# A change to a kernel

A Trainium2 kernel in Tile. Each change is traced through the code before it is run; then its result is given, and at the end why.

## The inputs

From the reference program:

~~~python
D_MODEL = 1024
BATCH = 1
SEQ = 1024
DEPTH = 2
N_MIXERS = 2
A_HEADS = 8
A_HEAD_DIM = 128
A_WIDTH = A_HEADS * A_HEAD_DIM
A_KV_LATENT = 256
IDX_HEADS = 8
IDX_DIM = 64
TOPK_MAX = 256
Q_BLOCK = 128
A_IN_COLS = A_WIDTH + A_KV_LATENT + IDX_HEADS * IDX_DIM + IDX_DIM + IDX_HEADS + A_WIDTH
B_HEADS = 4
B_WIDTH = 2 * D_MODEL
B_V_DIM = B_WIDTH // B_HEADS
B_QK_DIM = B_V_DIM // 2
B_QK_COLS = 2 * B_HEADS * B_QK_DIM
CONV_WIDTH = 4
CHUNK = 64
B_IN_COLS = B_QK_COLS + B_WIDTH + 2 * B_HEADS + B_WIDTH + B_WIDTH
N_A_LAYERS = (DEPTH + 1) // 2
N_B_LAYERS = DEPTH // 2
DEEPNORM_ALPHA = (2 * DEPTH) ** 0.25
DEEPNORM_BETA = (8 * DEPTH) ** -0.25
NORM_EPS = 1e-5
kernel_name = "dsa_mlstm_interleaved_deepnorm"
_drawn_inputs = setup_inputs
def setup_inputs(seed: int = 0) -> dict:
    key = jax.random.key(seed)
    ks = jax.random.split(key, 20)
    f32 = jnp.float32
    def nrm(k, shape, scale):
        return jax.random.normal(k, shape, f32) * scale
    nA, nB = N_A_LAYERS, N_B_LAYERS
    return {
        "x": nrm(ks[0], (BATCH, SEQ, D_MODEL), 1.0),
        "a_w_in": nrm(ks[1], (nA, D_MODEL, A_IN_COLS), D_MODEL ** -0.5),
        "a_kv_norm_g": 1.0 + nrm(ks[2], (nA, A_KV_LATENT), 0.02),
        "a_w_uk": nrm(ks[3], (nA, A_HEADS, A_HEAD_DIM, A_KV_LATENT), A_KV_LATENT ** -0.5),
        "a_w_uv": nrm(ks[4], (nA, A_HEADS, A_KV_LATENT, A_HEAD_DIM), A_KV_LATENT ** -0.5),
        "a_w_out": nrm(ks[5], (nA, A_WIDTH, D_MODEL), A_WIDTH ** -0.5 * DEEPNORM_BETA),
        "a_ln_g": 1.0 + nrm(ks[6], (nA, D_MODEL), 0.02),
        "a_ln_b": nrm(ks[7], (nA, D_MODEL), 0.02),
        "b_w_in": nrm(ks[8], (nB, D_MODEL, B_IN_COLS), D_MODEL ** -0.5),
        "b_i_bias": nrm(ks[9], (nB, B_HEADS), 0.1),
        "b_f_bias": jnp.linspace(3.0, 6.0, B_HEADS, dtype=f32)[None, :] + nrm(ks[10], (nB, B_HEADS), 0.1),
        "b_conv_w": nrm(ks[11], (nB, CONV_WIDTH, B_QK_COLS), CONV_WIDTH ** -0.5),
        "b_conv_b": nrm(ks[12], (nB, B_QK_COLS), 0.02),
        "b_head_norm_g": 1.0 + nrm(ks[13], (nB, B_HEADS, B_V_DIM), 0.02),
        "b_w_out": nrm(ks[14], (nB, B_WIDTH, D_MODEL), B_WIDTH ** -0.5 * DEEPNORM_BETA),
        "b_ln_g": 1.0 + nrm(ks[15], (nB, D_MODEL), 0.02),
        "b_ln_b": nrm(ks[16], (nB, D_MODEL), 0.02),
    }
def setup_inputs(seed=0):
    import zlib
    import numpy as np
    out = dict(_drawn_inputs(seed))
    spreads = {}
    factors = {'a_kv_norm_g': 8.0,
     'a_ln_g': 2.698,
     'b_i_bias': 200.0,
     'b_conv_b': 47.271,
     'b_head_norm_g': 85.546,
     'b_ln_g': 23.449,
     'b_ln_b': 23.425,
     'a_ln_b': 3.792}
    for name, (base, spread) in spreads.items():
        noise = np.random.default_rng([zlib.crc32(name.encode()), seed]).standard_normal(out[name].shape)
        drawn = base * np.exp(spread * noise) if base else spread * noise
        out[name] = __import__('jax').numpy.asarray(drawn.astype(out[name].dtype))
    for name, factor in factors.items():
        out[name] = (out[name] * factor).astype(out[name].dtype)
    return out
~~~

## The kernel

This version passes the check below. Parts that the changes do not touch are left out, as marked.

~~~python
from contextlib import ExitStack
import numpy as np
import concourse.bacc as bacc
import concourse.bass as bass
import concourse.tile as tile
from concourse import mybir
from concourse._compat import with_exitstack
from concourse.masks import make_identity
F32 = mybir.dt.float32
F32R = mybir.dt.float32r
BF16 = mybir.dt.bfloat16
I32 = mybir.dt.int32
AF = mybir.ActivationFunctionType
OP = mybir.AluOpType
T, D = 1024, 1024
NB = 8
EPS = 1e-5
ALPHA = float(4 ** 0.25)
KTOP = 256
A_H, A_HD, A_C = 8, 128, 256
I_H, I_D = 8, 64
B_H, B_QK, B_V = 4, 256, 512
BIG = 1e30
FILL = -1e38
@with_exitstack
def trunk(ctx, tc, I, out):
    nc = tc.nc
    PE, DVE, ACT, POOL, SP = nc.tensor, nc.vector, nc.scalar, nc.gpsimd, nc.sync
    consts = ctx.enter_context(tc.tile_pool(name="consts", bufs=1))
    dram = ctx.enter_context(tc.tile_pool(name="dram", bufs=1, space=bass.MemoryType.DRAM))
    ps = ctx.enter_context(tc.tile_pool(name="ps", bufs=1, space=bass.MemoryType.PSUM))
    xp = ctx.enter_context(tc.tile_pool(name="xp", bufs=16))
    wctx = ExitStack()
    wp = wctx.enter_context(tc.tile_pool(name="wp", bufs=3))
    def ps_a(name="pa"):
        return ps.tile([128, 512], F32, name=name, tag="a", bufs=4)
    def ps_y(name="py"):
        return ps.tile([128, 2, 512], F32, name=name, tag="y", bufs=2)
    def slab(name, dt=F32, shape=(128, 1024)):
        return xp.tile(list(shape), dt, name=name, tag="x", bufs=16)
    def f32(ap):
        return ap.bitcast(F32)
    def split_sb(src, h, l, eng=None):
        ACT.activation(h, src, AF.Copy)
        (eng or DVE).tensor_tensor(l, src, f32(h), op=OP.subtract)
    def mm3(o, sh, sl, mh, ml, start, stop):
        PE.matmul(o, lhsT=sh, rhs=mh, start=start, stop=False)
        PE.matmul(o, lhsT=sh, rhs=ml, start=False, stop=False)
        PE.matmul(o, lhsT=sl, rhs=mh, start=False, stop=stop)
    def load_w(src, shape, pool_l=False):
        st = wp.tile(list(shape), F32, name="w_st", tag="st", bufs=2)
        h = wp.tile(list(shape), F32R, name="w_h", tag="wh", bufs=3)
        l = wp.tile(list(shape), F32R, name="w_l", tag="wl", bufs=3)
        SP.dma_start(st[:], src)
        ACT.activation(h[:], st[:], AF.Copy)
        (POOL if pool_l else DVE).tensor_tensor(l[:], st[:], f32(h[:]), op=OP.subtract)
        return h, l
    ident = consts.tile([128, 128], F32, name="ident")
    make_identity(nc, ident)
    def rsqrt(x, n, pool, pre):
        t = pool.tile([128, n], I32, name=pre + "t", tag=pre + "t", bufs=2)
        y = pool.tile([128, n], F32, name=pre + "y", tag=pre + "y", bufs=2)
        u = pool.tile([128, n], F32, name=pre + "u", tag=pre + "u", bufs=2)
        DVE.tensor_scalar(t[:], x.bitcast(I32), 1, None, op0=OP.logical_shift_right)
        DVE.tensor_scalar(y[:].bitcast(I32), t[:], -1.0, 1597463007.0, op0=OP.mult, op1=OP.add)
        for i in range(3):
            DVE.tensor_tensor(u[:], y[:], y[:], op=OP.mult)
            DVE.scalar_tensor_tensor(u[:], u[:], -0.5, x, op0=OP.mult, op1=OP.mult)
            DVE.scalar_tensor_tensor(y[:], u[:], 1.5, y[:], op0=OP.add, op1=OP.mult)
        return y
    def rsqrt_act(x, pool, pre):
        y = pool.tile([128, 1], F32, name=pre + "y", tag=pre + "y", bufs=2)
        u = pool.tile([128, 1], F32, name=pre + "u", tag=pre + "u", bufs=2)
        ACT.activation(u[:], x, AF.Sqrt)
        DVE.reciprocal(y[:], u[:])
        DVE.tensor_tensor(u[:], y[:], y[:], op=OP.mult)
        DVE.scalar_tensor_tensor(u[:], u[:], -0.5, x, op0=OP.mult, op1=OP.mult)
        DVE.scalar_tensor_tensor(y[:], u[:], 1.5, y[:], op0=OP.add, op1=OP.mult)
        return y
    qctx = ExitStack()
    qp = qctx.enter_context(tc.tile_pool(name="qp", bufs=8, side="right"))
    actx = ExitStack()
    ap_ = actx.enter_context(tc.tile_pool(name="ap", bufs=1))
    z_dram = dram.tile([A_H, 128, 1024], F32, name="z_dram")
    xh_dram = dram.tile([NB, 128, 1024], F32, name="xh_dram")
    kv_g = consts.tile([128, 2], F32, name="kv_g")
# ... lines 87 to 90 left out
    def acc_view(c, hf, m):
        return yq[c][:m, hf, :] if c < 2 else aq[c - 2][hf][:m, :]
    zero = ap_.tile([128, 512], BF16, name="zero", tag="z", bufs=2)
# ... lines 94 to 96 left out
    for k in range(8):
        xs = ap_.tile([128, 1024], F32, name="xs", tag="p", bufs=4)
        st = wp.tile([128, 456], F32, name="w_st", tag="st", bufs=2)
        wh = wp.tile([128, 456], F32R, name="w_h", tag="wh", bufs=3)
        wl = wp.tile([128, 456], F32R, name="w_l", tag="wl", bufs=3)
# ... lines 102 to 117 left out
    def proj_T(src, pool_l=False):
        wh, wl = load_w(src, [128, 8, 128], pool_l)
        y = ps_y()
        for k in range(8):
            for hf in range(2):
                s = slice(hf * 512, hf * 512 + 512)
                mm3(y[:, hf, :], wh[:, k, :], wl[:, k, :], xh[k][:, s], xl[k][:, s], k == 0, k == 7)
        return y[:].rearrange("p a b -> p (a b)")
    qs = [qp.tile([128, 1024], F32R, name="qs", tag="q", bufs=8) for _ in range(8)]
    def stack_q(j, parts):
        for odd in range(2):
            q = qs[2 * j + odd]
            hp = slice(64, 128) if odd else slice(0, 64)
            lp = slice(0, 64) if odd else slice(64, 128)
            for src, t0, n in parts:
                o = slice(t0, t0 + n)
                ACT.activation(q[hp, o], src[hp], AF.Copy)
                DVE.tensor_tensor(q[lp, o], src[hp], f32(q[hp, o]), op=OP.subtract)
    KH = ap_.tile([128, 1024], F32R, name="KH", tag="c", bufs=4)
    KL = ap_.tile([128, 1024], F32R, name="KL", tag="c", bufs=4)
    wrow = ap_.tile([128, 1024], F32, name="wrow", tag="p", bufs=4)
# ... lines 139 to 152 left out
    wcol = consts.tile([128, 8, 8], F32, name="wcol")
# ... lines 154 to 157 left out
    nd = ap_.tile([128, 1024], F32, name="nd", tag="p", bufs=4)
    POOL.iota(nd[:], pattern=[[1, 1024]], base=-896, channel_multiplier=-1,
              allow_small_or_imprecise_dtypes=True)
    M = [ap_.tile([128, 128 * (b + 1)], F32, name=f"M{b}", tag=f"M{b}") for b in range(NB)]
# ... lines 162 to 166 left out
    def scores(b):
        n = 128 * (b + 1)
        nch = 1 if n <= 512 else 2
        w = n // nch
        for ch in range(nch):
            o = slice(ch * w, ch * w + w)
            for h in range(8):
                a = ps_a("sc")
                q = qs[h][:, b * 128:b * 128 + 128]
                PE.matmul(a[:, :w], lhsT=q, rhs=KH[:, o], start=True, stop=False)
                PE.matmul(a[:, :w], lhsT=q, rhs=KL[:, o], start=False, stop=True)
                if h % 2 == 0:
                    r2 = ap_.tile([128, 2, 512], F32, name="r", tag="z", bufs=2)
                r = r2[:, h % 2, :]
                ACT.activation(r[:, :w], a[:, :w], AF.Relu)
                if h == 0:
                    DVE.tensor_scalar(M[b][:, o], r[:, :w], wcol[:, b, h:h + 1], None, op0=OP.mult)
                else:
                    DVE.scalar_tensor_tensor(M[b][:, o], r[:, :w], wcol[:, b, h:h + 1], M[b][:, o],
                                             op0=OP.mult, op1=OP.add)
        POOL.affine_select(M[b][:, n - 128:n], M[b][:, n - 128:n], pattern=[[-1, 128]],
                           compare_op=OP.is_ge, fill=FILL, base=0, channel_multiplier=1)
    def z_unit(h):
        y = proj_T(I["w_z"][h], True)
        z = ap_.tile([128, 1024], F32, name="zs", tag="p", bufs=4)
        ACT.activation(z[:], y, AF.Silu)
        SP.dma_start(z_dram[h], z[:])
    sel_state = {}
    def sel_init(g, blocks, on_act):
        n = len(blocks)
        cand = ap_.tile([128, n], I32, name=f"cand{g}", tag=f"cand{g}")
        cnt = ap_.tile([128, n], F32, name=f"cnt{g}", tag=f"cnt{g}")
        t = ap_.tile([128, n], I32, name=f"selt{g}", tag=f"selt{g}")
        junk = ap_.tile([128, 1024], BF16, name="junk", tag="tl" if on_act else "th", bufs=4)
        POOL.memset(junk[:, 0:1], 0.0)
        DVE.memset(cand[:], 0)
        sel_state[g] = (blocks, on_act, cand, cnt, t, junk)
    def sel_step(g, bit):
        blocks, on_act, cand, cnt, t, junk = sel_state[g]
        for i, b in enumerate(blocks):
            j = junk[:, :128 * (b + 1)]
            if on_act:
# ... lines 209 to 227 left out
    def wide():
        return ap_.tile([128, 1024], F32, name="wide", tag="z", bufs=2)
    def sel_final(g):
# ... lines 231 to 233 left out
        gt = ap_.tile([128, n], F32, name=f"gt{g}", tag=f"cnt{g}")
        def count(thr, op):
            for i, b in enumerate(blocks):
                DVE.tensor_scalar(junk[:, :128 * (b + 1)], M[b][:], thr[:, i:i + 1], None,
                                  op0=op, op1=OP.add, accum_out=gt[:, i:i + 1])
        if on_act:
            nx = ap_.tile([128, n], F32, name=f"nx{g}", tag=f"nx{g}")
            pr = ap_.tile([128, n], I32, name=f"pr{g}", tag=f"pr{g}")
# ... lines 242 to 248 left out
        need = ap_.tile([128, n], F32, name=f"need{g}", tag=f"selt{g}")
        DVE.tensor_scalar(need[:], gt[:], -1.0, float(KTOP), op0=OP.mult, op1=OP.add)
        for i, b in enumerate(blocks):
            w = 128 * (b + 1)
            eq, pf = (wide()[:, :w] for _ in range(2))
# ... lines 254 to 261 left out
    ckss = ap_.tile([128, 8], F32, name="ckss", tag="ckss")
    def ckv_a():
        w = [load_w(I["w_ckv"][i], [128, 4, 256], True) for i in range(2)]
        for tp in range(4):
            if tp % 2 == 0:
                ckf.append(ap_.tile([128, 4, 256], F32, name="ckf", tag="z", bufs=2))
# ... lines 268 to 279 left out
    def ckv_b():
        nonlocal ckh, ckl
        ckh = [ap_.tile([128, 1024], F32R, name="ckh", tag="c", bufs=4) for _ in range(2)]
        ckl = [ap_.tile([128, 1024], F32R, name="ckl", tag="c", bufs=4) for _ in range(2)]
# ... lines 284 to 301 left out
    def q_unit(h):
        y = proj_T(I["w_q"][h], True)
        q[h] = qp.tile([128, 1024], F32, name="qf", tag="q", bufs=8)
        ACT.activation(q[h][:], y, AF.Copy, scale=float(A_HD ** -0.5 * 2.0 ** (h + 1)))
    kT, V, Vf, uw = {}, {}, {}, {}
    def load_u(p):
        uw[p] = load_w(I["w_ukv"][p], [128, 2, 2, 256])
# ... lines 309 to 322 left out
    def v_piece(p, i):
# ... lines 324 to 329 left out
        if i == 0:
            Vf[p] = ap_.tile([128, 4, 256], F32, name="vf", tag="z", bufs=2)
# ... lines 332 to 343 left out
    def q_split(h, eng=POOL):
        qh, ql = slab("qh", F32R), slab("ql", F32R)
        split_sb(q[h][:], qh[:], ql[:], eng)
        qsp[h] = (qh, ql)
    og = [None] * 8
    def z_load(h):
        og[h] = qp.tile([128, 1024], F32, name="og", tag="q", bufs=8)
        SP.dma_start(og[h][:], z_dram[h])
    PR = {}
    pcnt = []
    def soft(h, g):
# ... lines 355 to 357 left out
        P = []
        for b in (2 * g, 2 * g + 1):
# ... lines 360 to 370 left out
            if i < 4:
                p = ap_.tile([128, 1024], F32, name="p", tag="p", bufs=4)
            else:
                p = wp.tile([128, 1024], F32, name="p", tag=("wh", "wl")[i - 4], bufs=3)
            pv = p[:, :n].rearrange("p (a b) -> p a b", a=nch)
            mx = ap_.tile([128, 1], F32, name="mx", tag="mx", bufs=4)
            sm = ap_.tile([128, 1], F32, name="sm", tag="sm", bufs=4)
# ... lines 378 to 386 left out
    def attend(h, g):
        P = PR.pop((h, g))
# ... lines 389 to 391 left out
        for jp in range(g + 1):
# ... lines 393 to 401 left out
            th = ap_.tile([128, 512], F32R, name="pth", tag="th", bufs=4)
            tl = ap_.tile([128, 512], F32R, name="ptl", tag="tl", bufs=4)
# ... lines 404 to 406 left out
            if last:
                pf = ap_.tile([128, 128], F32, name="pf", tag="pf", bufs=3)
# ... lines 409 to 419 left out
        DVE.tensor_tensor(og[h][:, t], o[:, :256], og[h][:, t], op=OP.mult)
    for i, b in enumerate((7, 4, 3, 6, 2, 5)):
        scores(b)
        z_unit(i)
# ... lines 424 to 453 left out
    soft(*steps[1])
    for i, (h, g) in enumerate(steps):
        if i + 2 < len(steps):
            soft(*steps[i + 2])
# ... lines 458 to 462 left out
    x2p = x2ctx.enter_context(tc.tile_pool(name="x2p", bufs=16))
    lctx = ExitStack()
    lp = lctx.enter_context(tc.tile_pool(name="lp", bufs=1))
    lnA = consts.tile([128, 2, 8], F32, name="lnA")
    SP.dma_start(lnA[:], I["a_lnT"])
    W = []
    for k in range(8):
        st = wp.tile([128, 1024], F32, name="w_st", tag="st", bufs=2)
# ... lines 471 to 475 left out
    def x2tile(name, dt=F32R):
        return x2p.tile([128, 4, 512], dt, name=name, tag="x2", bufs=8)
    X1 = [[(x2tile("x1h"), x2tile("x1l")) for _ in range(2)] for _ in range(2)]
    x1 = [[tuple(v[:, k % 4, :] for v in X1[k // 4][i]) for i in range(2)] for k in range(8)]
    def ln_stats(r, pool, pre):
        st = pool.tile([128, 2, 6], F32, name=pre + "st", tag=pre + "st", bufs=2)
        mv = pool.tile([128, 2], F32, name=pre + "mv", tag=pre + "mv", bufs=2)
        for i in range(2):
            DVE.bn_stats(st[:, i, :], r[:, i * 512:i * 512 + 512])
        DVE.bn_aggr(mv[:], st[:].rearrange("p a b -> p (a b)"))
        DVE.tensor_scalar(mv[:, 1:2], mv[:, 1:2], EPS, None, op0=OP.add)
        return mv, rsqrt_act(mv[:, 1:2], pool, pre + "r")
    for b in range(NB):
        t = slice(b * 128, b * 128 + 128)
        xr = lp.tile([128, 1024], F32, name="xr", tag="xr", bufs=1)
        SP.dma_start(xr[:], I["x"][t, :])
        oh = wp.tile([128, 8, 128], F32R, name="oh", tag="wh", bufs=3)
        ol = wp.tile([128, 8, 128], F32R, name="ol", tag="wl", bufs=3)
# ... lines 494 to 500 left out
        r = lp.tile([128, 1024], F32, name="r", tag="r", bufs=2)
# ... lines 502 to 522 left out
    vb = vctx.enter_context(tc.tile_pool(name="vb", bufs=1, side="right"))
    bp = bctx.enter_context(tc.tile_pool(name="bp", bufs=1, side="right"))
    X_dram = dram.tile([B_H, NB, 128, 2312], F32, name="X_dram")
    qk_dram = dram.tile([B_H, 128, 4, 1024], F32, name="qk_dram")
    G_dram = dram.tile([B_H, NB, 128, 4, 128], F32, name="G_dram")
    D_dram = dram.tile([B_H, 128, 1024], F32, name="D_dram")
    row_dram = dram.tile([2, B_H, 1024], F32, name="row_dram")
    r_dram = dram.tile([NB, 128, 1024], F32, name="r_dram")
    dec_dram = dram.tile([2, B_H, NB], F32, name="dec_dram")
    conv_w = consts.tile([128, 16, 4], F32, name="conv_w")
    SP.dma_start(conv_w[:], I["conv_w"])
    conv_b = consts.tile([128, 16], F32, name="conv_b")
    SP.dma_start(conv_b[:], I["conv_b"])
    hn_g = consts.tile([128, 16], F32, name="hn_g")
    SP.dma_start(hn_g[:], I["hn_g"])
    bias = consts.tile([36, 1], F32, name="bias")
    SP.dma_start(bias[:], I["if_bias"])
    one_zero = consts.tile([128, 4], F32, name="one_zero")
    POOL.memset(one_zero[:, 0:1], 1.0)
    POOL.memset(one_zero[:, 1:4], 0.0)
    acol = consts.tile([128, NB, B_H], F32, name="acol")
    emcol = consts.tile([128, NB, B_H], F32, name="emcol")
    wscol = consts.tile([128, B_H, NB], F32, name="wscol")
    dec = consts.tile([128, B_H, NB], F32, name="dec")
    GC, GV = [], []
    def gates():
# ... lines 549 to 551 left out
        li = bp.tile([4, 1024], F32, name="li", tag="li")
        small = consts.tile([4, 2 * NB], F32, name="small")
        for i in range(2):
            ACT.activation(li[:, i * 512:i * 512 + 512], y[i][0:4], AF.Identity, bias=bias[0:4, 0:1])
        R = [bp.tile([36, 1024], F32, name=f"f{i}", tag=f"f{i}") for i in range(5)]
        F = [r[32:36, :] for r in R]
# ... lines 558 to 597 left out
    def gate_cols():
        li, m = GV
        a = ps_a("gt")
        for i, src in enumerate((li, m)):
            for c in range(NB):
                PE.transpose(a[:, (i * 8 + c) * 4:(i * 8 + c) * 4 + 4], src[:, c * 128:c * 128 + 128],
# ... lines 604 to 611 left out
    def gate_tables():
        for h in range(B_H):
            Ab = ci_tile("Ab", F32)
            SP.dma_start(Ab[:], row_dram[0, h].partition_broadcast(128))
            Av = Ab[:].rearrange("p (c t) -> p c t", c=NB)
            POOL.affine_select(Av, Av, pattern=[[0, NB], [1, 128]], compare_op=OP.is_ge, fill=BIG, base=0,
                               channel_multiplier=-1)
            for c in range(NB):
                ACT.activation(Av[:, c, :], Av[:, c, :], AF.Exp, scale=-1.0, bias=acol[:, c, h:h + 1])
            SP.dma_start(D_dram[h], Ab[:])
    XH, XL, XK, XP, XN = 512, 1412, 516, 772, 900
    VE = [(vb.tile([128, 2, 258], F32R, name=f"vh{i}", tag=f"vh{i}"),
           vb.tile([128, 2, 258], F32R, name=f"vl{i}", tag=f"vl{i}")) for i in range(2)]
# ... lines 625 to 628 left out
    def v_unit(c0, c1, on_slabs):
# ... lines 630 to 633 left out
        for i in range(8 // g):
            st = wp.tile([128, g, n], F32, name="v_st", tag="st", bufs=2)
            SP.dma_start(st[:], I["w_vg"][:, g * i:g * i + g, c0:c1])
            if i < 3 and not on_slabs:
                wh = wp.tile([128, g, n], F32R, name="v_h", tag="wh", bufs=3)
                wl = wp.tile([128, g, n], F32R, name="v_l", tag="wl", bufs=3)
# ... lines 640 to 645 left out
        if nv < n:
            G = slab("G", F32, (128, NB, 36))
# ... lines 648 to 671 left out
    TT = {}
    XT = []
    def right_factors(j):
        b1 = bp.tile([128, 2, 512], F32, name="b1", tag="b1")
        b2 = bp.tile([128, 2, 512], F32, name="b2", tag="b2")
# ... lines 677 to 680 left out
        f = bp.tile([128, 2, 512], F32, name="tf", tag="tf")
# ... lines 682 to 694 left out
    def v_unit7(h):
        A = {n: (4 * (i % 2), (h + i // 2) * 512) for i, n in enumerate(("A11", "A12", "A21", "A22"))}
        u, u3 = x2tile("u", F32), x2tile("u3", F32)
        def load(n, j, t=None):
            k, c = A[n]
            if t is None:
                t = wp.tile([128, 2, 512], F32, name="f_st", tag="st", bufs=2)
            SP.dma_start(t[:], I["w_vg"][:, k + 2 * j:k + 2 * j + 2, c:c + 512])
            return t
        S1, S2 = ([load(n, j, vs.tile([128, 2, 512], F32, name=s, tag=s, bufs=2)) for j in range(2)]
                  for s, n in (("S1", "A21"), ("S2", "A11")))
        def factor(j, right):
# ... lines 707 to 716 left out
            wh = wp.tile([128, 2, 512], F32R, name="f_h", tag="wh", bufs=3)
            wl = wp.tile([128, 2, 512], F32R, name="f_l", tag="wl", bufs=3)
            split_sb(t[:], wh[:], wl[:])
            return wh, wl
        def put(i, tb, a, p):
            c = sa.tile([128, 512], F32, name="c", tag="u", bufs=3)
            DVE.tensor_tensor(c[:], a, p, op=OP.add)
            vh, vl = VE[tb % 2]
            cv = c[:].rearrange("p (j n) -> p j n", j=2)
            ACT.activation(vh[:, :, 0:256], cv, AF.Copy)
            DVE.tensor_tensor(vl[:, :, 0:256], cv, f32(vh[:, :, 0:256]), op=OP.subtract)
            for o, v in ((XH, vh), (XL, vl)):
                SP.dma_start(X_dram[h + i, tb, :, o:o + XK], f32(v[:].rearrange("p j n -> p (j n)")))
        def p1(tb, p):
            ACT.activation(u[:, tb], p, AF.Copy)
        def p2(tb, p):
            put(0, tb, u[:, tb], p)
        def p6(tb, p):
            DVE.tensor_tensor(u[:, tb], u[:, tb], p, op=OP.add)
        def p7(tb, p):
            DVE.tensor_tensor(u3[:, tb], u[:, tb], p, op=OP.add)
        def p4(tb, p):
            put(1, tb, u3[:, tb], p)
        def p5(tb, p):
            put(1, 4 + tb, u3[:, tb], p)
            DVE.tensor_tensor(u[:, tb], u[:, tb], p, op=OP.add)
        def p3(tb, p):
            put(0, 4 + tb, u[:, tb], p)
        for n, (right, done) in enumerate((("B11", p1), ("B21", p2), ("T2", p6), ("T3", p7), ("T4", p4),
                                           ("T1", p5), ("B22", p3))):
            if n % 2:
# ... lines 748 to 760 left out
    class Pair:
        def __init__(self, src, i, n, out, post):
            self.src, self.i, self.n, self.out, self.post = src, i, n, out, post
            self.spare = []
        def prep0(self):
            S = [128, 2, 512]
            s1, s2 = (wp.tile(S, F32, name="p_st", tag="st", bufs=2) for _ in range(2))
            for s, i in ((s1, self.i), (s2, self.i + 1)):
                SP.dma_start(s[:].rearrange("p a b -> p (a b)"), self.src[i].rearrange("p k c -> p (k c)"))
            self.s, self.L = (s1, s2), {}
            self.group(s1[:], "A11", "A12")
        def group(self, src, a, b):
            S = [128, 2, 512]
            g = (wp.tile(S, F32R, name="p_h", tag="wh", bufs=3),
                 wp.tile(S, F32R, name="p_l", tag="wl", bufs=3))
            split_sb(src, g[0][:], g[1][:])
            self.L[a], self.L[b] = (g, 0), (g, 1)
        def prep1(self):
            s1, s2 = self.s
            f = self.f = sa.tile([128, 3, 512], F32, name="p_f", tag="pf")
            DVE.tensor_tensor(f[:, 1], s2[:, 0], s2[:, 1], op=OP.add)
            DVE.tensor_tensor(f[:, 0], f[:, 1], s1[:, 0], op=OP.subtract)
            self.group(f[:, 0:2], "S2", "S1")
            DVE.tensor_tensor(s2[:, 0], s1[:, 0], s2[:, 0], op=OP.subtract)
            DVE.tensor_tensor(f[:, 2], s1[:, 1], f[:, 0], op=OP.subtract)
        def prep2(self):
            self.group(self.s[1][:], "S3", "A22")
        def prep3(self):
            g3 = (sa.tile([128, 512], F32R, name="p_h3", tag="h3"),
                  sa.tile([128, 512], F32R, name="p_l3", tag="l3"))
            split_sb(self.f[:, 2], g3[0][:], g3[1][:])
            self.L["S4"] = (g3, None)
        def product(self, o, left, right):
            g, e = self.L[left]
            h, l = ((x[:] if e is None else x[:, e]) for x in g)
            for k in range(4):
                c = slice(k * 128, k * 128 + 128)
                mm3(o, h[:, c], l[:, c], *TT[right, k], k == 0, k == 3)
            return o
        def plus(self, u, p):
            t = self.tile("u", 3)
            DVE.tensor_tensor(t, u, p, op=OP.add)
            return t
        def tile(self, tag, bufs):
            if self.spare:
                return self.spare.pop(0)
            return sa.tile([128, 512], F32, name=tag, tag=tag, bufs=bufs)[:]
        def last(self, between):
            R = [row_tile("u") for _ in range(2)]
            self.spare = [R[0][:, 0:512], R[0][:, 512:1024], R[1][:, 0:512]] + 4 * [R[1][:, 512:1024]]
            self.s1()
            self.s6()
            self.s5()
            between(0)
            self.u3 = self.plus(self.u2, self.product(ps_a("p7")[:], "S3", "T3"))
            self.out(1, 1, self.u3, self.y[:, 0])
            self.s4()
            between(1)
            self.s2()
            between(2)
            self.s3(False)
        def s1(self):
            p = self.product(ps_a("p1")[:], "A11", "B11")
            self.u1 = self.tile("u", 3)
            ACT.activation(self.u1, p, AF.Copy)
        def s2(self):
            self.out(0, 0, self.u1, self.product(ps_a("p2")[:], "A12", "B21"))
        def s6(self):
            self.u2 = self.plus(self.u1, self.product(ps_a("p6")[:], "S2", "T2"))
        def s5(self):
            self.y = ps_y("ys")
            self.product(self.y[:, 0], "S1", "T1")
        def s7(self):
            self.u3 = self.plus(self.u2, self.product(ps_a("p7")[:], "S3", "T3"))
            self.out(1, 1, self.u3, self.y[:, 0])
        def s4(self):
            self.out(1, 0, self.u3, self.product(ps_a("p4")[:], "A22", "T4"))
        def s3(self, post=True):
            u = self.u2
            DVE.tensor_tensor(u, u, self.product(self.y[:, 1], "S4", "B22"), op=OP.add)
            self.out(0, 1, u, self.y[:, 0])
            if post:
                self.post()
    def row_tile(name):
        return sp.tile([128, 1024], F32, name=name, tag="y", bufs=5)
    SG = {}
    def o_pair(h, i, n):
        t = SG[h, i] = []
        def out(r, c, a, p):
            if not t:
                t.extend([row_tile("sg"), row_tile("sg")])
            d = t[r][:, c * 512:c * 512 + 512]
            DVE.tensor_tensor(d, a, p, op=OP.add)
            ACT.activation(d, d, AF.Sigmoid)
        return Pair(I["w_o"], 4 * h + 2 * i, n, out, lambda: None)
    def z_pair(h, i, n):
        def out(r, c, a, p):
            t = SG[h, i]
            vt = 2 * i + r
            d = t[r][:, c * 512:c * 512 + 512]
            z = pair.tile("z", 1)
            DVE.tensor_tensor(z, a, p, op=OP.add)
            ACT.activation(z, z, AF.Silu)
            DVE.scalar_tensor_tensor(d, z, hn_g[:, 4 * h + vt:4 * h + vt + 1], d,
                                     op0=OP.mult, op1=OP.mult)
        def post():
            for r, t in enumerate(SG.pop((h, i))):
                SP.dma_start(G_dram[h][:, :, 2 * i + r, :].rearrange("c p t -> p c t"),
                             t[:].rearrange("p (c t) -> p c t", c=NB))
        pair = Pair(I["w_z1"], 4 * h + 2 * i, n, out, post)
        return pair
    def qk_pair(h, i, n):
        t = []
        def out(r, c, a, p):
            if not t:
                t.extend([row_tile("yq"), row_tile("yq")])
            DVE.tensor_tensor(t[r][:, c * 512:c * 512 + 512], a, p, op=OP.add)
        def post():
            for r, y in enumerate(t):
                w = 4 * h + 2 * i + r
                acc = row_tile("acc")
                ACT.activation(acc[:], y[:], AF.Identity, scale=conv_w[:, w, 3:4], bias=conv_b[:, w:w + 1])
                for j in range(1, 4):
                    DVE.scalar_tensor_tensor(acc[:, j:], y[:, 0:1024 - j], conv_w[:, w, 3 - j:4 - j],
                                             acc[:, j:], op0=OP.mult, op1=OP.add)
                ACT.activation(acc[:], acc[:], AF.Silu)
                SP.dma_start(qk_dram[h][:, 2 * i + r, :], acc[:])
        return Pair(I["w_qk"], 4 * h + 2 * i, n, out, post)
    class ChunkInputs:
        def __init__(self, h, g):
            self.h, self.g = h, g
        def load(self):
            h, o = self.h, slice(self.g * 512, self.g * 512 + 512)
            qk, e = x2tile("cqk", F32), x2tile("ce", F32)
            self.qk = [qk[:, i, :] for i in range(4)]
            self.Dt, self.gb, self.ph, self.pl = (e[:, i, :] for i in range(4))
            SP.dma_start(qk[:, 2:4, :], qk_dram[h][:, 2:4, o])
            SP.dma_start(qk[:, 0:2, :], qk_dram[h][:, 0:2, o])
            SP.dma_start(self.Dt, D_dram[h][:, o])
            SP.dma_start(self.gb, row_dram[1, h, o].partition_broadcast(128))
        def put(self, o, n, c0, nc_, t):
            SP.dma_start(X_dram[self.h][c0:c0 + nc_, :, o:o + n].rearrange("c p t -> p c t"),
                         f32(t).rearrange("p (c t) -> p c t", c=nc_))
        def scores(self):
            qk, c0 = self.qk, 4 * self.g
            a = ps_a("ms")
            for c in range(4):
                s = slice(c * 128, c * 128 + 128)
                PE.matmul(a[:, s], lhsT=qk[2][:, s], rhs=qk[0][:, s], start=True, stop=False)
                PE.matmul(a[:, s], lhsT=qk[3][:, s], rhs=qk[1][:, s], start=False, stop=True)
            p = self.Dt
            DVE.scalar_tensor_tensor(p, a[:], 1.0 / 16, p, op0=OP.mult, op1=OP.mult)
            ph, pl = self.ph.bitcast(F32R), self.pl.bitcast(F32R)
            split_sb(p, ph, pl)
            self.put(XH + XP, 128, c0, 4, ph)
            self.put(XL + XP, 128, c0, 4, pl)
            for i in range(2):
                DVE.scalar_tensor_tensor(qk[i], qk[i], 1.0 / 16, self.gb, op0=OP.mult, op1=OP.mult)
                q = ci_tile("qhl", F32R)
                split_sb(qk[i], q[:, 0:512], q[:, 512:1024])
                self.put(128 * i, 128, c0, 4, q[:, 0:512])
                self.put(256 + 128 * i, 128, c0, 4, q[:, 512:1024])
        def keys(self, g):
            kt = ps_a("kt")
            c0 = 4 * self.g + 2 * g
            for c in range(2):
                t = slice((2 * g + c) * 128, (2 * g + c) * 128 + 128)
                for i in range(2):
                    PE.transpose(kt[:, c * 256 + i * 128:c * 256 + i * 128 + 128], self.qk[2 + i][:, t],
                                 ident[:])
            kk = ci_tile("kk", F32R)
            for c in range(2):
                w = wscol[:, self.h, c0 + c:c0 + c + 1]
                s, hs, ls = (slice(o + c * 256, o + c * 256 + 256) for o in (0, 0, 512))
                ACT.activation(kk[:, hs], kt[:, s], AF.Copy, scale=w)
                DVE.scalar_tensor_tensor(kk[:, ls], kt[:, s], w, f32(kk[:, hs]), op0=OP.mult, op1=OP.subtract)
            self.put(XH + XK, 256, c0, 2, kk[:, 0:512])
            self.put(XL + XK, 256, c0, 2, kk[:, 512:1024])
    def load_w2(k, st, h, l):
        SP.dma_start(st[:], I["b_w_out"][k])
        split_sb(st[:], h[:], l[:])
        return h, l
    W2 = {}
    v_unit(1792, 2056, False)
    gates()
    gate_cols()
    v_unit(1024, 1536, True)
    XT += [slab("T", F32R, (128, 2, 512)) for _ in range(8)]
    right_factors(2)
    right_factors(3)
    right_factors(0)
    right_factors(1)
    v_unit(1536, 1792, False)
    bctx.close()
    actx, sctx = ExitStack(), ExitStack()
    sa = actx.enter_context(tc.tile_pool(name="sa", bufs=1))
    vs = vctx.enter_context(tc.tile_pool(name="vs", bufs=1, side="right"))
    v_unit7(0)
    vctx.close()
    sp = sctx.enter_context(tc.tile_pool(name="sp", bufs=1, side="right"))
    def ci_tile(name, dt):
        return sp.tile([128, 1024], dt, name=name, tag="ci", bufs=2)
    order = ctx.enter_context(ExitStack())
    order.enter_context(tc.manual_schedule(engines={PE.engine}))
    qk = [(qk_pair, h, i) for h in range(B_H) for i in range(2)]
    oz = [[(f, h, i) for f in (o_pair, z_pair)] for h in range(B_H) for i in range(2)]
    todo = qk[:3] + oz[0] + qk[3:5] + oz[1] + qk[5:7] + oz[2] + qk[7:] + sum(oz[3:], [])
    pairs = [f(h, i, n) for n, (f, h, i) in enumerate(todo)]
    units = {n: ChunkInputs(u // 2, u % 2) for u, n in enumerate((3, 4, 7, 8, 11, 12, 15, 17))}
    staged = {}
    def w2_stage(k, st):
        staged[k] = st
        SP.dma_start(st, I["b_w_out"][k])
    def w2_split(k):
        W2[k] = slab("wo2", F32R), slab("wo2", F32R)
        split_sb(staged.pop(k), *(v[:] for v in W2[k]))
    p = pairs[0]
    for f in (p.prep0, p.prep1, p.prep2, p.prep3, p.s1, p.s2):
        f()
    for n, p in enumerate(pairs[:-1]):
        q = pairs[n + 1]
        u = units.get(n)
        if n + 1 in units:
            units[n + 1].load()
        if n == 19:
            for k in (0, 2):
                st = x2tile("w2_st", F32)
                for i in range(2):
                    w2_stage(k + i, st[:, 2 * i:2 * i + 2, :].rearrange("p a b -> p (a b)"))
            for k in (4, 5):
                w2_stage(k, ci_tile("w2_st", F32)[:])
        q.prep0()
        p.s6()
        p.s5()
        q.prep1()
        p.s7()
        if n == 1:
            gate_tables()
        if u:
            u.scores()
        if q != pairs[-1]:
            q.s1()
        if u:
            u.keys(0)
        p.s4()
        q.prep2()
        if q != pairs[-1]:
            q.s2()
        if u:
            u.keys(1)
        p.s3()
        q.prep3()
    ST, IN = {}, {}
    def views(q, hi, lo, G):
        qs = [q[:, i * 128:i * 128 + 128] for i in range(4)] if q is not None else None
        k = [v[:, XK + i * 128:XK + i * 128 + 128] for v in (hi, lo) for i in range(2)]
        p = [v[:, XP:XP + 128] for v in (hi, lo)]
        vh, vl = (v[:, 0:XK].rearrange("p (j n) -> p j n", j=2) for v in (hi, lo))
        return qs, k, p, vh, vl, G
    order.close()
    seam = ctx.enter_context(ExitStack())
    seam.enter_context(tc.manual_schedule(engines={e.engine for e in (PE, ACT, DVE, SP)}))
    X0 = {}
    def between(i):
        if i == 0:
            for h in range(2):
                X0[h] = slab("X0", F32R), slab("X0", F32R)
                for v, o in zip(X0[h], (XH, XL)):
                    SP.dma_start(f32(v[:, 0:XN]), X_dram[h, 0, :, o:o + XN])
        if i < 2:
            w2_split(2 * i)
            w2_split(2 * i + 1)
    w2_stage(6, row_tile("w2_st")[:])
    pairs[-1].last(between)
    actx.close()
    x2ctx.close()
    wctx.close()
    mp = ctx.enter_context(tc.tile_pool(name="mp", bufs=1))
    def m_load(h, c):
        if (h, c) in ((0, 0), (1, 0)):
            q, v = None, X0[h]
        else:
            X = mp.tile([128, XL + XN], F32R, name="X", tag="X", bufs=3)
            o = 0 if c else XH
            SP.dma_start(f32(X[:, o:]), X_dram[h, c][:, o:])
            q, v = X[:, 0:XH], (X[:, XH:XH + XN], X[:, XL:XL + XN])
        G = mp.tile([128, 512], F32, name="sG", tag="sG", bufs=4)
        SP.dma_start(G[:], G_dram[h, c].rearrange("p v t -> p (v t)"))
        IN[h, c] = views(q, *v, G)
    def next_loads(s):
        if s + 1 < len(steps):
            hp1, c1 = steps[s + 1]
            for h in (2 * hp1, 2 * hp1 + 1):
                m_load(h, c1)
    steps = [(hp, c) for hp in range(2) for c in range(NB)]
    next_loads(0)
    pairs[-1].post()
    next_loads(-1)
    lnt = [mp.tile([128, 1024], F32, name=n, tag=n) for n in ("ga", "ba")]
    def lnt_load():
        for t_, n in zip(lnt, ("a_ln_g", "a_ln_b")):
            SP.dma_start(t_[:], I[n].partition_broadcast(128))
            DVE.tensor_scalar(t_[:], t_[:], ALPHA, None, op0=OP.mult)
    def s4(name):
        return mp.tile([128, 1024], F32, name=name, tag="s4", bufs=3)
    def w2m():
        return ep.tile([128, 1024], F32R, name="wo2", tag="w2", bufs=8)
    def m_num(h, c, hr, ss):
        q, _, p, vh, vl, _ = IN[h, c]
        e = h % 2
        num = ps_y("num")
        for j in range(2):
            mm3(num[:, j, :258], *p, vh[:, j, :], vl[:, j, :], True, c == 0)
        if c:
            Cf, Ch, Cl = ST[h]
            for j in range(2):
                for i in range(2):
                    mm3(num[:, j, :258], q[i], q[2 + i], Ch[:, i, j, :], Cl[:, i, j, :], False, i == 1)
        ACT.activation(hr[:, e, :, :], num[:, :, :258], AF.Copy)
        ACT.activation(num[:, :, :256], num[:, :, :256], AF.Square, accum_out=ss[:, e:e + 1])
    def m_update(h, c):
        _, k, _, vh, vl, _ = IN[h, c]
        if c == NB - 1:
            return
        if c == 0:
            ST[h] = (mp.tile([128, 2, 2, 258], F32, name="Cf", tag="Cf", bufs=2),
                     mp.tile([128, 2, 2, 258], F32R, name="Ch", tag="Ch", bufs=2),
                     mp.tile([128, 2, 2, 258], F32R, name="Cl", tag="Cl", bufs=2))
        Cf, Ch, Cl = ST[h]
        dc = dec[:, h, c:c + 1]
        for i in range(2):
            u = ps_y("up")
            for j in range(2):
                mm3(u[:, j, :258], k[i], k[2 + i], vh[:, j, :], vl[:, j, :], True, True)
            if c == 0:
                ACT.activation(Cf[:, i], u[:, :, :258], AF.Copy)
            else:
                DVE.scalar_tensor_tensor(Cf[:, i], Cf[:, i], dc, u[:, :, :258], op0=OP.mult, op1=OP.add)
            split_sb(Cf[:, i], Ch[:, i], Cl[:, i])
    def m_den(hp, c, hr, ss):
        den = mp.tile([128, 2], F32, name="den", tag="den", bufs=2)
        dn = hr[:, :, 0, 256]
        DVE.tensor_tensor(den[:], dn, emcol[:, c, 2 * hp:2 * hp + 2], op=OP.max)
        DVE.scalar_tensor_tensor(den[:], dn, -1.0, den[:], op0=OP.mult, op1=OP.max)
        DVE.scalar_tensor_tensor(den[:], den[:], EPS * B_V, den[:], op0=OP.mult, op1=OP.mult)
        DVE.tensor_tensor(den[:], den[:], ss[:], op=OP.add)
        DVE.tensor_scalar(den[:], den[:], 1.0 / B_V, None, op0=OP.mult)
        rs = rsqrt(den[:], 2, mp, "mr")
        for e in range(2):
            ACT.activation(hr[:, e, :, 0:256], hr[:, e, :, 0:256], AF.Copy, scale=rs[:, e:e + 1])
    def m_tail(h, c, hr):
        G = IN.pop((h, c))[5]
        e = h % 2
        at = ps_a("hT")
        for vt in range(4):
            PE.transpose(at[:, vt * 128:vt * 128 + 128],
                         hr[:, e, vt // 2, (vt % 2) * 128:(vt % 2) * 128 + 128], ident[:])
        hT = mp.tile([128, 512], F32, name="hT", tag="hT", bufs=1)
        DVE.tensor_tensor(hT[:], at[:], G[:], op=OP.mult)
        oh = mp.tile([128, 512], F32R, name="oh", tag="oh", bufs=2)
        ol = mp.tile([128, 512], F32R, name="ol", tag="ol", bufs=2)
        split_sb(hT[:], oh[:], ol[:])
        return oh, ol
    def out_mm(y, s, hp, O, ks):
        for k in ks:
            oh, ol = O[k // 4]
            c = slice((k % 4) * 128, (k % 4) * 128 + 128)
            w = W2[8 * hp + k]
            mm3(y[:, :s.stop - s.start], oh[:, c], ol[:, c], w[0][:, s], w[1][:, s], k == 0, k == 7)
    class Out:
        def __init__(self, hp, b, O):
            self.hp, self.b, self.O = hp, b, O
            cuts = (0, 512, 768, 1024) if hp and b == NB - 1 else (0, 512, 1024)
            self.parts = [slice(cuts[i], cuts[i + 1]) for i in range(len(cuts) - 1)]
            self.r = s4("r")
            SP.dma_start(self.r[:], (r_dram if hp else xh_dram)[b])
            if not hp:
                for t_, op in zip(lnt, (OP.mult, OP.add)):
                    DVE.tensor_tensor(self.r[:], self.r[:], t_[:], op=op)
            else:
                self.st = mp.tile([128, 4, 6], F32, name="fst", tag="fst", bufs=2)
            self.y = {}
        def mm(self, i, ks):
            if i not in self.y:
                self.y[i] = ps_a("yo")
            out_mm(self.y[i], self.parts[i], self.hp, self.O, ks)
            if ks[-1] == 7:
                s, r = self.parts[i], self.r
                DVE.tensor_tensor(r[:, s], r[:, s], self.y[i][:, :s.stop - s.start], op=OP.add)
                if self.hp:
                    for j in range(s.start // 256, s.stop // 256):
                        DVE.bn_stats(self.st[:, j, :], r[:, j * 256:j * 256 + 256])
        def end(self):
            b, r = self.b, self.r
            if not self.hp:
                SP.dma_start(r_dram[b], r[:])
                return
            mv = mp.tile([128, 2], F32, name="fmv", tag="fmv", bufs=2)
            DVE.bn_aggr(mv[:], self.st[:].rearrange("p a b -> p (a b)"))
            DVE.tensor_scalar(mv[:, 1:2], mv[:, 1:2], EPS, None, op0=OP.add)
            rs = rsqrt_act(mv[:, 1:2], mp, "fr")
            for s in self.parts:
                DVE.scalar_tensor_tensor(r[:, s], r[:, s], mv[:, 0:1], lnc[0][:, s], op0=OP.subtract,
                                         op1=OP.mult)
            for s in self.parts:
                DVE.scalar_tensor_tensor(r[:, s], r[:, s], rs[:, 0:1], lnc[1][:, s], op0=OP.mult, op1=OP.add)
                SP.dma_start(out[b * 128:b * 128 + 128, s], r[:, s])
    lnc = []
    prev = None
    K8 = list(range(8))
    for s, (hp, c) in enumerate(steps):
        A, Bh = 2 * hp, 2 * hp + 1
        hr = mp.tile([128, 2, 2, 258], F32, name="hr", tag="hr", bufs=2)
        ss = mp.tile([128, 2], F32, name="mss", tag="mss", bufs=2)
        m_num(A, c, hr, ss)
        m_num(Bh, c, hr, ss)
        late = s == NB + 1
        if prev and not late:
            prev.mm(0, K8)
        if s == 0:
            for k in (4, 5):
                w2_split(k)
        m_update(A, c)
        if prev and not late:
            prev.mm(1, K8[:4])
        m_update(Bh, c)
        if s:
            next_loads(s)
        else:
            w2_split(6)
            sctx.close()
            ep = ctx.enter_context(tc.tile_pool(name="ep", bufs=1, side="right"))
            w2_stage(7, s4("w2_st")[:])
        m_den(hp, c, hr, ss)
        if prev:
            if late:
                prev.mm(0, K8)
# ... lines 1198 to 1200 left out
        O = [m_tail(h, c, hr) for h in (A, Bh)]
# ... lines 1202 to 1209 left out
        if s == NB:
            for k in range(12, 16):
                W2[k] = load_w2(k, s4("w2_st"), slab("wo2", F32R), slab("wo2", F32R))
            for n, tg in (("b_ln_g", "ga"), ("b_ln_b", "ba")):
                t_ = mp.tile([128, 1024], F32, name=n, tag=tg)
# ... lines 1215 to 1230 left out
    def colT(m):
        n = m.shape[1] // 128
        return c(m.reshape(8, 128, n, 128).transpose(2, 1, 0, 3))
# ... lines 1234 to 1244 left out
    def perm(m):
        n = m.shape[0]
        return m.reshape(n, 2, 4, 256).transpose(0, 2, 1, 3).reshape(n, 2048)
# ... lines 1248 to 1260 left out
def kernel(**inputs):
# ... lines 1262 to 1264 left out
    for name, a in pack(inputs).items():
        arrays[f"in_{name}_dram"] = a
        I[name] = nc.dram_tensor(f"in_{name}_dram", a.shape, mybir.dt.from_np(a.dtype),
                                 kind="ExternalInput").ap()
    out = nc.dram_tensor("out_0_dram", (1, T, D), F32, kind="ExternalOutput").ap()
# ... lines 1270 to 1274 left out
~~~

## The check

Each version is built for the chip and then run in the instruction-level simulator with its race detector on. The run must end, and the outputs must be finite and agree with the reference within bounds. A version can fail by a data race, a semaphore race, a deadlock, NaN or inf, wrong values, a read of memory that it has not written, or a refusal by the build. The simulator fills memory that was never written with NaN and refuses most reads of bytes that still belong to an earlier tile. Tile gives a tile its slot at its first write; tiles of one tag take their slots in the order in which the code first writes them, while other ready work may be reordered; a deadlock over slots is found when the kernel is built.

## Change 1, to the kernel above

~~~diff
--- before.py
+++ after.py
@@ -964,9 +964,10 @@
     order.enter_context(tc.manual_schedule(engines={PE.engine}))
     qk = [(qk_pair, h, i) for h in range(B_H) for i in range(2)]
     oz = [[(f, h, i) for f in (o_pair, z_pair)] for h in range(B_H) for i in range(2)]
-    todo = qk[:3] + oz[0] + qk[3:5] + oz[1] + qk[5:7] + oz[2] + qk[7:] + sum(oz[3:], [])
+    todo = (qk[:2] + oz[0] + qk[2:4] + oz[1] + qk[4:5] + oz[2] + qk[5:6] + oz[3] + qk[6:]
+            + sum(oz[4:], []))
     pairs = [f(h, i, n) for n, (f, h, i) in enumerate(todo)]
-    units = {n: ChunkInputs(u // 2, u % 2) for u, n in enumerate((3, 4, 7, 8, 11, 12, 15, 17))}
+    units = {n: ChunkInputs(u // 2, u % 2) for u, n in enumerate((2, 3, 6, 7, 12, 13, 16, 17))}
     staged = {}
     def w2_stage(k, st):
         staged[k] = st
@@ -994,7 +995,7 @@
         p.s5()
         q.prep1()
         p.s7()
-        if n == 1:
+        if n == 0:
             gate_tables()
         if u:
             u.scores()
~~~

### Trace

1. Hunk one, `todo`: reorders the 24 entries of `pairs`; this touches the `st`, `wh`, `wl`, `y` and `u` tags, `SG`, `qk_dram` and `G_dram`. Hunk one, `units`: new keys 2, 3, 6, 7, 12, 13, 16, 17 for the eight `ChunkInputs`; this moves the `x2` and `ci` tiles and the reads of `qk_dram`, `D_dram`, `row_dram`. Hunk two: `gate_tables()` moves from trip 1 to trip 0; this touches `ci` tiles, `row_dram[0]`, `acol`, `D_dram`.

2. The new list by index: 0 qk(0,0), 1 qk(0,1), 2 o(0,0), 3 z(0,0), 4 qk(1,0), 5 qk(1,1), 6 o(0,1), 7 z(0,1), 8 qk(2,0), 9 o(1,0), 10 z(1,0), 11 qk(2,1), 12 o(1,1), 13 z(1,1), 14 qk(3,0), 15 qk(3,1), then 16 to 23 for `oz[4:]`. The count is 2+2+2+2+1+2+1+2+2+8 = 24, and no pair is lost or doubled. Every z follows its own o, so `SG[h, i]` exists when `z_pair.out` reads it, and `SG.pop` comes in its post. The last entry is still z(3,1), which `last` and the later `pairs[-1].post()` handle.

3. Does the earlier `gate_tables` read its inputs too soon? `gates()` and `gate_cols()` stand far above the loop, and `sp`, which holds the `ci` tag, is opened before it. The inside of `gates` and `gate_cols` is partly left out, but both calls precede trip 0 as they preceded trip 1. `D_dram[h]` is written in trip 0 after `p.s7()`. The first load is now in trip 1, so `SP.dma_start(self.Dt, D_dram[h][:, o])` follows its writer.

4. When is each half of `qk_dram[h]` written? `qk_pair.post` runs `SP.dma_start(qk_dram[h][:, 2 * i + r, :], acc[:])`, and post is called only in `s3`, through `if post: self.post()`. In the loop `p = pairs[n]` and `p.s3()` is near the end of trip n. Thus pair 0 writes rows 0 and 1 of `qk_dram[0]` at the end of trip 0, and pair 1 writes rows 2 and 3 at the end of trip 1.

5. When is it read? `if n + 1 in units: units[n + 1].load()` stands at the head of trip n, before `q.prep0()`. With key 2, the load of unit (h=0, g=0) is in trip 1. It issues `SP.dma_start(qk[:, 2:4, :], qk_dram[h][:, 2:4, o])`. Could another statement already have written rows 2:4? The printed writers of `qk_dram` are the posts alone, and the only post for (0, 1) is that of pair 1, at the end of the same trip, after `p.s7()`, `p.s4()` and the rest. The read is therefore traced before the write.

6. Could scheduling rescue it? Dependencies come from the order in which the code traces accesses: the read comes first, so the later store becomes a write-after-read successor of the load. No order lets the store go ahead of it. `manual_schedule` names only `PE.engine` and adds nothing for these DMAs.

7. The original as a check on the count: keys 3, 7, 11, 15 gave loads in trips 2, 6, 10, 14, while qk(h,1) stood at 1, 5, 9, 13; each load came one trip after the post. New: loads in trips 1, 5, 11, 15 with qk(h,1) at 1, 5, 11, 15. All four heads' first units are early by one trip. The second units, with loads in 2, 6, 12, 16, fall after the posts.

8. What follows: `qk_dram` is a single-buffer DRAM tile, with its rows 2:4 of head 0 never written at that moment, so those bytes hold the NaN fill. They arrive in `qk[2]` and `qk[3]`, both operands of the first `PE.matmul` pair in `scores` and the sources of the transposes in `keys`. The value would spread into P, K and the output if the read itself were let through.

9. Slots, briefly: a unit takes two `x2` tiles of 8, and units are used in adjacent trips as before; the w2 staging at n == 19 comes after unit 17 is done. The `y` tag still sees at most an o/z pair's two rows with a qk pair's rows between neighbours. No wait cycle appears in the printed lines.

10. Weighing: reading the unwritten half of `qk_dram[0]` is certain on every schedule and is met in trip 1, before any derived NaN can be computed. The forecast is a failure as a read of never-written memory; NaN on the way is the nearest alternative label.

Verdict before the run: it reads memory that it has not written, or goes out of bounds (chance of passing: 3 in 100).

### Result

The version produced NaN or inf.

~~~text
NonfiniteError: qk_dram_6296 has 131072 nan elements, 100%
~~~

## Trying a fix

Steps 4 to 7 found it: the message's 131072 is 128 * 2 * 512, the `qk[:, 2:4, :]` load of `qk_dram`. Each key must be at least the index of qk(h,1) plus 2: 3, 7, 13, 17. The second units held those keys, so they move too.

~~~diff
--- before.py
+++ after.py
@@ -968,5 +968,5 @@
             + sum(oz[4:], []))
     pairs = [f(h, i, n) for n, (f, h, i) in enumerate(todo)]
-    units = {n: ChunkInputs(u // 2, u % 2) for u, n in enumerate((2, 3, 6, 7, 12, 13, 16, 17))}
+    units = {n: ChunkInputs(u // 2, u % 2) for u, n in enumerate((3, 4, 7, 8, 13, 14, 17, 18))}
     staged = {}
     def w2_stage(k, st):
~~~

First loads now stand in trips 2, 6, 12, 16, after the posts of trips 1, 5, 11, 15; `todo` and the early `gate_tables()` stay. The last unit runs in trip 18, before the staging at `n == 19` takes `x2` and `ci` tiles. At most 5 `y` rows are live, in transitions the old order also had. The remaining risk is that units now run beside qk pairs, under the fixed PE order. Chance of passing: 90 in 100.

The patched version passed the check.

The run confirms that the new keys order every load after its store and bring no slot deadlock; the patched version was not run on a chip. The patch cures the fault and keeps the new `todo` and the early `gate_tables()`, though no run tested either hunk alone. Each unit comes one trip later than change 1 placed it; for heads 0 and 1 the keys are 3, 4, 7 and 8 again, as before change 1. For heads 1 to 3 another place to mend is `todo`, with both qk(h,0) and qk(h,1) at least two entries before the head's first unit's key; for head 0, with key 2, `todo` alone cannot do it.

## Why change 1 failed

The rule comes from the code and the statement of the check: a DRAM tile holds nothing until a store fills it, and the simulator fills never-written memory with NaN. A load that the code issues before its producer's store is not made to wait for it. Before the change, each head's first load opened the trip right after the one at whose end the head's last post stood.

A run on a chip would go wrong too: the load would take stale DRAM bytes into the scores and keys (not run).

The trace in hindsight. The forecast of a failure and of its cause was right, but not the label: the verdict named a read of unwritten memory, and the result is NaN or inf, which step 10 gave only as the nearest alternative. Step 5 decided it, with step 7's four-head count; step 8 foresaw that the NaN fill is what the load carries in.

False words: step 4, "post is called only in `s3`": `pairs[-1].post()` calls it too, though for a z pair. Step 9, "units are used in adjacent trips as before": the earlier keys ended 15 and 17, not adjacent. Step 9, "at most an o/z pair's two rows with a qk pair's rows": with two neighbouring qk pairs the tag can hold, at the first one's post, its 2 rows, the next one's first row and 2 `acc` tiles, 2 + 1 + 2 = 5, which is `bufs=5`.

Step 3 leaned on calls whose bodies are partly left out. The patched version passed with `gate_tables()` still in trip 0 and the new `todo` unchanged, so in that version neither brings a second fault that the check finds.

To carry over. When a software pipeline's order list is changed together with a table of trip numbers, place for each consumer the trip and position of its load against the trip and position of its producer's final store; here the load opens a trip and the store closes it, so equal trip numbers are one too early.
